# A change to a kernel

A Trainium2 kernel in raw Bass. Each change is traced through the code before it is run; then its result is given, and at the end why.

## The inputs

From the reference program:

~~~python
D_MODEL = 1024
BATCH = 1
SEQ = 256
DEPTH = 2
N_META = 16
A_HEADS = 8
A_HEAD_DIM = 64
KV_LATENT = 128
IDX_HEADS = 8
IDX_DIM = 64
TOPK_MAX = 256
Q_BLOCK = 128
R_HEADS = 4
R_QK_DIM = 64
R_V_DIM = 128
R_CHUNK = 128
ROPE_BASE = 10000.0
N_EXPERTS = 64
N_GROUPS = 8
TOP_GROUPS = 4
TOP_K = 8
D_EXPERT = 256
D_SHARED = 256
ROUTE_SCALE = 2.5
MOE_BLOCK = 128
DN_ALPHA = (2 * DEPTH) ** 0.25
DN_BETA = (8 * DEPTH) ** -0.25
EPS = 1e-6
IN_COLS = (A_HEADS * A_HEAD_DIM, KV_LATENT, IDX_HEADS * IDX_DIM, IDX_DIM, IDX_HEADS,
           R_HEADS * R_QK_DIM, R_HEADS * R_QK_DIM, R_HEADS * R_V_DIM, R_HEADS * R_V_DIM)
D_IN = sum(IN_COLS)
SPLIT_POINTS = tuple(int(v) for v in np.cumsum(IN_COLS)[:-1])
V_COL_START = SPLIT_POINTS[6]
V_COL_END = SPLIT_POINTS[7]
MIX_WIDTH = A_HEADS * A_HEAD_DIM + R_HEADS * R_V_DIM
kernel_name = "hymba_dsa_retnet_deepnorm_moe"
_drawn_inputs = setup_inputs
def setup_inputs(seed: int = 0) -> dict:
    key = jax.random.key(seed)
    ks = jax.random.split(key, 24)
    L = DEPTH
    def nrm(k, shape, scale):
        return jax.random.normal(k, shape, jnp.float32) * scale
    x = nrm(ks[0], (BATCH, SEQ, D_MODEL), 1.0)
    meta_tokens = nrm(ks[1], (N_META, D_MODEL), 1.0)
    w_in = nrm(ks[2], (L, D_MODEL, D_IN), D_MODEL ** -0.5)
    w_in = w_in.at[:, :, V_COL_START:V_COL_END].multiply(DN_BETA)
    w_uk = nrm(ks[3], (L, A_HEADS, A_HEAD_DIM, KV_LATENT), KV_LATENT ** -0.5)
    w_uv = nrm(ks[4], (L, A_HEADS, KV_LATENT, A_HEAD_DIM), KV_LATENT ** -0.5 * DN_BETA)
    kv_norm_w = 1.0 + nrm(ks[5], (L, KV_LATENT), 0.02)
    ret_norm_w = 1.0 + nrm(ks[6], (L, R_HEADS * R_V_DIM), 0.02)
    w_o = nrm(ks[7], (L, MIX_WIDTH, D_MODEL), MIX_WIDTH ** -0.5 * DN_BETA)
    ln1_g = 1.0 + nrm(ks[8], (L, D_MODEL), 0.02)
    ln1_b = nrm(ks[9], (L, D_MODEL), 0.02)
    w_router = nrm(ks[10], (L, D_MODEL, N_EXPERTS), D_MODEL ** -0.5)
    router_bias = nrm(ks[11], (L, N_EXPERTS), 0.01)
    w_gate = nrm(ks[12], (L, N_EXPERTS, D_MODEL, D_EXPERT), D_MODEL ** -0.5)
    w_up = nrm(ks[13], (L, N_EXPERTS, D_MODEL, D_EXPERT), D_MODEL ** -0.5)
    w_down = nrm(ks[14], (L, N_EXPERTS, D_EXPERT, D_MODEL), D_EXPERT ** -0.5 * DN_BETA)
    ws_gate = nrm(ks[15], (L, D_MODEL, D_SHARED), D_MODEL ** -0.5)
    ws_up = nrm(ks[16], (L, D_MODEL, D_SHARED), D_MODEL ** -0.5)
    ws_down = nrm(ks[17], (L, D_SHARED, D_MODEL), D_SHARED ** -0.5 * DN_BETA)
    ln2_g = 1.0 + nrm(ks[18], (L, D_MODEL), 0.02)
    ln2_b = nrm(ks[19], (L, D_MODEL), 0.02)
    return {"x": x, "meta_tokens": meta_tokens, "w_in": w_in, "w_uk": w_uk, "w_uv": w_uv,
            "kv_norm_w": kv_norm_w, "ret_norm_w": ret_norm_w, "w_o": w_o,
            "ln1_g": ln1_g, "ln1_b": ln1_b, "w_router": w_router, "router_bias": router_bias,
            "w_gate": w_gate, "w_up": w_up, "w_down": w_down,
            "ws_gate": ws_gate, "ws_up": ws_up, "ws_down": ws_down,
            "ln2_g": ln2_g, "ln2_b": ln2_b}
def setup_inputs(seed=0):
    import zlib
    import numpy as np
    out = dict(_drawn_inputs(seed))
    spreads = {}
    factors = {'kv_norm_w': 8.0, 'ret_norm_w': 3.068}
    for name, (base, spread) in spreads.items():
        noise = np.random.default_rng([zlib.crc32(name.encode()), seed]).standard_normal(out[name].shape)
        drawn = base * np.exp(spread * noise) if base else spread * noise
        out[name] = __import__('jax').numpy.asarray(drawn.astype(out[name].dtype))
    for name, factor in factors.items():
        out[name] = (out[name] * factor).astype(out[name].dtype)
    return out
~~~

## The kernel

This version passes the check below. Parts that the changes do not touch are left out, as marked.

~~~python
from contextlib import ExitStack
import numpy as np
import concourse.bass as bass
from concourse import mybir
F32 = mybir.dt.float32
I32 = mybir.dt.int32
ALU = mybir.AluOpType
ACT = mybir.ActivationFunctionType
AX = mybir.AxisListType.X
D = 1024
SEQ = 256
DEPTH = 2
# ... lines 13 to 18 left out
E, GROUPS, TOP_GROUPS = 64, 8, 4
F = 256
EPS = 1e-6
ALPHA = (2 * DEPTH) ** 0.25
ROUTE_SCALE = 2.5
KC = D // 128
# ... lines 25 to 29 left out
PAIRS = E // 2
LOADS = [[11] * 6 + [10] * 3, [11] * 5 + [10] * 4 + [1]]
TENTH = 9
def place(l, at, part):
    n = 3 * at + part
# ... lines 35 to 55 left out
        for name in names:
            at += 1
            t[name] = at
        tables.append(t)
    return tables
def with_meta(l, names, meta):
    return names + ([meta] if l == 0 else [])
PROJ_ORDER = [["v1", "v2", "v0", "ki", "ckv", "qi0", "qi1", "qi2", "qi3", "qa0", "qa1", "qa2", "qa3",
               "qk1", "qk2", "qk0"] + with_meta(l, ["g1", "g2"], "g0") for l in range(DEPTH)]
ON_DVE = ("ki", "qi1", "qi3")
PROJ = tally(PROJ_ORDER)
PROJ_ACT = tally([[n for n in row if n not in ON_DVE] for row in PROJ_ORDER])
PROJ_DVE = tally([[n for n in row if n in ON_DVE] for row in PROJ_ORDER])
PROJ_BANK = {"v1": 6, "v2": 5, "v0": 2, "ki": 3, "ckv": 4, "qi0": 0, "qi1": 1, "qi2": 2, "qi3": 3, "qa0": 0, "qa1": 1,
             "qa2": 2, "qa3": 3, "qk1": 0, "qk2": 1, "qk0": 0, "g1": 1, "g2": 0, "g0": 1}
FILL = [{2: ("qk2", 0, 4), 4: ("qk2", 4, 8), 6: ("qk0", 0, 8), 8: ("g1", 0, 4), 10: ("g1", 4, 8), 12: ("g2", 0, 4),
         14: ("g2", 4, 8)} for l in range(DEPTH)]
FILL[0][16] = ("g0", 0, 8)
EVENTS = ["start", (0, 0), (0, 1), (1, 0)]
TURN_ORDER = {"start": [1, 2, 0], (0, 0): [0, 1, 2], (0, 1): [1, 2, 0], (1, 0): [1, 2]}
TURN_BANKS = {"start": {1: (5, 7), 2: (0, 1), 0: (7,)}, (0, 1): {1: (5, 7), 2: (0, 1), 0: (7,)},
              (0, 0): {0: (6,), 1: (4, 5), 2: (2, 3)}, (1, 0): {1: (4, 5), 2: (2, 3)}}
TURNED = dict(zip(EVENTS, tally([[(n, half) for n in TURN_ORDER[e] for half in range(1 if n == 0 else 2)] for e in EVENTS])))
FEATURE_ACT = dict(zip(EVENTS, tally([[n for n in TURN_ORDER[e] if n for _ in range(1 if e == "start" else 4)]
                                      for e in EVENTS])))
FEATURE_DVE = dict(zip(EVENTS, tally([TURN_ORDER[e] for e in EVENTS])))
NORMS = [(0, 0), (0, 1), (1, 0), (1, 1)]
NORM_ORDER = dict(TURN_ORDER)
NORM_ORDER[(1, 1)] = [1, 2]
NORM = dict(zip(NORMS, tally([NORM_ORDER[i] for i in NORMS])))
NORM_HALF = dict(zip(NORMS[:3], tally([[n for n in NORM_ORDER[i] if n] for i in NORMS[:3]])))
HALVES = [[(1, 0), (1, 1), (2, 0), (2, 1)]] * DEPTH
MIXED = tally([([(0, 0)] if l == 0 else []) + HALVES[l] for l in range(DEPTH)])
SUM_ORDER = [HALVES[l] + ([(0, 0)] if l == 0 else []) for l in range(DEPTH)]
# ... lines 90 to 95 stand in the diff
RET_ORDER = [[1, 2, 0], [1, 2]]
RET = tally(RET_ORDER)
RET_ALL = [RET[l][RET_ORDER[l][-1]] for l in range(DEPTH)]
RET_BANK = {1: 4, 2: 5, 0: 6}
SCORE_BANK = [4, 5, 2, 3]
OUT_A_BANK = [0, 1, 7, 0]
ROT_BANK = {1: 2, 2: 3, 0: 6}
DEC = 256 + 128
JOBS = [with_meta(0, [], (0, None)) + [(2, h) for h in range(8)] + [(1, h) for h in range(8)],
        [(2, h) for h in range(8)] + [(1, h) for h in range(8)]]
JOB_BASE = [0, 17]
LATENT = [[(0, [0])] + [(g + 1, list(range(1 + 4 * g, 5 + 4 * g))) for g in range(4)],
          [(g + 1, list(range(4 * g, 4 * g + 4))) for g in range(4)]]
LATENT_BASE = [0, 5]
CONSTS = [("ident", 128), ("ones", 128), ("alpha", 128), ("cos", 96), ("sin", 96), ("decay", 4 * DEC), ("decay0", T),
          ("causal", 144 + 272), ("causal0", 16), ("iota_t", T), ("tri", 64), ("quarter", 1), ("gate_at", PAIRS)]
N_CONST = sum(n for _, n in CONSTS)
TENTH_AT = 384
def shape_constants():
    p = np.arange(128)
    c = {"ident": np.eye(128), "ones": np.ones((128, 128)), "alpha": ALPHA * np.eye(128)}
    half = R_QK // 2
    inv = (np.float32(10000.0) ** (-np.arange(half, dtype=np.float32) / np.float32(half))).astype(np.float32)
    cos, sin = np.zeros((128, 3, half)), np.zeros((128, 3, half))
    for n, (t0, w) in enumerate(CHUNKS):
        ang = ((t0 + p).astype(np.float32)[:, None] * inv).astype(np.float32).astype(np.float64)
        cos[:, n], sin[:, n] = np.cos(ang), np.sin(ang)
    c["cos"], c["sin"] = cos.reshape(128, -1), sin.reshape(128, -1)
    log_g = np.log1p(-np.exp(np.linspace(np.log(1.0 / 32), np.log(1.0 / 512), R_HEADS)))
    ahead = np.arange(T)[None, :] - p[:, None]
    fall = [np.where(ahead >= 0, np.exp(np.maximum(ahead, 0) * g) * R_QK ** -0.5, 0.0) for g in log_g]
    c["decay"] = np.concatenate([f[:, cols] for f in fall for cols in (slice(0, 256), slice(0, 128))], axis=1)
    c["decay0"] = np.concatenate([np.where(np.arange(32)[:, None] < META, f[0:32], 0.0) for f in fall], axis=0)
    c["causal"] = np.concatenate([np.where(np.arange(KEYS[n])[None, :] <= CHUNKS[n][0] + p[:, None], 0.0, NEG)
# ... lines 130 to 133 left out
    c["gate_at"] = E * FAR + 2 * np.arange(PAIRS)[None, :] + (p // 64)[:, None]
    c["quarter"] = (4 * FAR + p // 32)[:, None]
    return np.concatenate([np.asarray(c[n], np.float64) for n, _ in CONSTS], axis=1).astype(np.float32)
def decoder_kernel(nc, a, out):
    ctx = ExitStack()
    with ctx:
# ... lines 140 to 143 left out
        def per_layer(name):
            return [sem(f"{name}_{l}") for l in range(DEPTH)]
        bank = [ctx.enter_context(nc.psum_tensor(f"bank{i}", [128, 512], F32)) for i in range(8)]
        ln_gT = sb("ln_gT", [128, 2, DEPTH, KC])
        ln_bT = sb("ln_bT", [128, 2, DEPTH, KC])
# ... lines 149 to 214 left out
        mo = carve([("xg", XG_ROOM), ("xgT", 2 * 1024), ("slot7", 2048), ("selg", 2 * T), ("left", T),
# ... lines 216 to 219 left out
        mo.update({name: region[:, at:at + n] for name, at, n in
                   (("y", 12360, 2 * 1024), ("hsT", 14536, 2 * T), ("list", 15080, CAP), ("idf", 15144, PAIRS), ("gsel", 15176, 2))})
        HIDDEN_AT = 4096
        mo.update({name: arena[:, HIDDEN_AT + j * F:HIDDEN_AT + (j + 1) * F] for j, name in enumerate(("sg", "ha", "h", "h2"))})
# ... lines 224 to 236 left out
        xgT = mo["xgT"].rearrange("p (b k s) -> p b k s", b=2, k=KC)
# ... lines 238 to 243 left out
        hidden = [mo["hid0"], mo["selg"][:, 0:F], mo["selg"][:, F:2 * F]]
        hsT = mo["hsT"].rearrange("p (j t) -> p j t", j=2)
        BEST_AT = 7472 + 192 + T + 2 * 192
        gate_up = {1: mo["hsT"][:, 0:2 * F], 2: region[:, BEST_AT:BEST_AT + 2 * F]}
        wsd = mx["lat"][:, 0:2048].rearrange("p (j n) -> p j n", j=2)
        wsgu = region[:, XG_ROOM:XG_ROOM + 4096].rearrange("p (k n) -> p k n", k=KC)
        rank_i = sb("rank_i", [128, 5 * PAIRS], I32)
# ... lines 251 to 359 left out
        gates_used = per_layer("gates_used")
        gu_done = per_layer("gu_done")
        ht_done = per_layer("ht_done")
        y_done = per_layer("y_done")
        scattered = per_layer("scattered")
        sig_ready = per_layer("sig_ready")
        y_ready = per_layer("y_ready")
        selg_ready = per_layer("selg_ready")
        ha_ready = per_layer("ha_ready")
        h_ready = per_layer("h_ready")
        xt_ready = per_layer("xt_ready")
# ... lines 371 to 400 left out
        def _(sp):
            def load_in(l, s, k0=0, k1=KC, arrived=None):
                src = w_in_v[l:l + 1, :, k0:k1, IN_COLS[s][0]:IN_COLS[s][1]].rearrange("l p k n -> (l p) k n")
                sp.dma_start(in_slot(s)[:, k0:k1, :], src).then_inc(arrived or w_in_in[s], 16)
# ... lines 405 to 411 left out
            def load_part(l, p, at, part, freed=None, user=None):
                s = place(l, at, part)[0]
                if freed is not None:
                    used, per = ((gates_used[l], 1), (gu_done[l], 1), (y_done[l], 2))[part if user is None else user]
                    sp.wait_ge(used, per * freed)
                src = (gate_v, up_v, down_v)[part][bass.ds(l * PAIRS + p, 1)].rearrange("o p e n -> (o p) e n")
# ... lines 418 to 422 left out
            def load_tenth_half(l, e):
                src = gate_v[bass.ds(l * PAIRS + 3, 1)].rearrange("o p e n -> (o p) e n")
                sp.dma_start(slot(TENTH)[e], src[:, e, :]).then_inc(slot_in[TENTH], 16)
            def load_next_in(l, rounds, skipped=False):
                for s in range(6):
                    used, per = ((gates_used[l - 1], 1), (gu_done[l - 1], 1), (y_done[l - 1], 2))[s % 3]
                    sp.wait_ge(used, per * (rounds * PAIRS + PAIRS - 1 + s // 3))
# ... lines 430 to 449 left out
            for l in range(DEPTH):
# ... lines 451 to 468 left out
                sp.dma_start(wsgu[:, :, 0:F], wsg_v[l:l + 1].rearrange("l p (k n) -> (l p) k n", k=KC)).then_inc(ws_gate_up_in, 16)
                sp.dma_start(wsgu[:, :, F:2 * F], wsu_v[l:l + 1].rearrange("l p (k n) -> (l p) k n", k=KC)).then_inc(ws_gate_up_in, 16)
# ... lines 471 to 495 left out
                def load_shifted(r):
                    for n in range(10, 19):
                        load_part(l, n // 3, n // 3, n % 3, r * PAIRS + (n - 10) // 3 + 1, user=(n - 10) % 3)
                    for n in range(19, 27):
                        load_part(l, n // 3, n // 3, n % 3, r * PAIRS + n // 3 - 2)
                def load_pairs(r):
                    if l == 1:
                        load_shifted(r)
                    with sp.Fori(3 if l else 1, PAIRS // 3) as i:
                        for group in range(3):
                            for part in range(3):
                                load_part(l, i * 3 + group, (9 if l else 3) + group, part, r * PAIRS + i * 3 + group - 2)
                    for p in range(PAIRS - 2, PAIRS):
                        for part in range(3):
                            load_part(l, p, p, part, r * PAIRS + p - 2)
                load_pairs(0)
                with sp.If(most > CAP):
                    with sp.Fori(1, ROUNDS) as r:
                        for p in range(3):
                            for part in range(3):
                                load_part(l, p, p, part, r * PAIRS)
                        if l == 1:
                            load_part(l, 3, 3, 0, r * PAIRS)
                        load_pairs(r)
                    if l + 1 < DEPTH:
                        load_next_in(l + 1, EXTRA)
                if l + 1 < DEPTH:
# ... lines 523 to 530 left out
        def _(pe):
            ident = k["ident"]
            mm = pe.matmul
# ... lines 534 to 551 left out
                pe.wait_ge(hT_dve, FEATURE_DVE[event][n])
            own = ident[0:64, 0:64].rearrange("p (q e) -> p e q", e=2)
            def turn_list_half(half):
                for e in range(2):
                    b = 2 * e + half
                    last = mm(bank[7][:, PAIRS * (b + 1):PAIRS * (b + 2)], mo["quads"][0:64, 128 * half:128 * half + 128],
                              own[:, e, :], start=True, stop=True)
                return last
            def turn_list_rest():
                for e in range(2):
                    mm(bank[7][64 * e:64 * e + 64, 0:PAIRS], mo["list"][0:64, :], own[:, e, :], start=True, stop=True)
                return turn_list_half(1)
            def turn_lists(l, r):
                hold_here(pe, quads_ready[l], r + 2)
                turn_list_half(0)
                turn_list_rest().then_inc(list_turned[l], 1)
            def scatter(l, u, n, half, stop=False):
                if n == 0:
                    for q, o in enumerate(meta_quads(SUM_BANKS[0][0], 256)):
                        last = mm(o, selg[:, u, 0:META], y_sb[:, u, q * 256:(q + 1) * 256], start=False, stop=stop,
                                  skip_group_check=True)
                else:
                    t0, w = CHUNKS[n]
                    last = mm(bank[SUM_BANKS[n][half]][0:w, :], selg[:, u, t0:t0 + w], y_sb[:, u, half * 512:(half + 1) * 512],
                              start=False, stop=stop, skip_group_check=True)
                return last
            h_split = mo["h"].rearrange("p (f j) -> p j f", j=2)
            def round_(l, r, shared_piece=None):
                def pair(p, u, at, i=0, opens=False):
                    def arrived(part):
                        s, turn = place(l, at, part)
                        if s == TENTH:
                            pe.wait_ge(slot_in[s], r * 32 + 32)
                        else:
# ... lines 586 to 607 stand in the diff
                            scatter(l, 1 - u, 0, 0)
# ... lines 609 to 614 stand in the diff
                    pe.wait_ge(h_ready[l], r * 32 + p + 1)
                    for j in range(2):
# ... lines 617 to 623 stand in the diff
                    w = arrived(2).rearrange("p e (j n) -> p e j n", j=2)
                    for half in range(2):
                        for j in range(2):
                            for e in range(2):
                                last = mm(bank[6 + half][64 * e:64 * e + 64, :],
                                          mo["h2"][:, j * 128 + 64 * e:j * 128 + 64 * e + 64],
                                          w[:, e, j, half * 512:(half + 1) * 512], start=(j == 0), stop=(j == 1))
                        last.then_inc(y_done[l], 1)
                def six_pairs(i, lead=0):
                    for at in range(2, 8):
                        pair((i + lead) * 6 + at, at % 2, 6 * lead + at, i)
                pair(0, 0, 0, opens=True)
                pair(1, 1, 1)
                if l:
                    six_pairs(0)
                with pe.Fori(0, PAIRS // 6 - 1 - l) as i:
                    six_pairs(i, l)
                six_pairs(PAIRS // 6 - 1 - l, l)
            def last_sums(l, r, done):
                pe.wait_ge(selg_ready[l], r * 32 + 32)
                for at, (n, half) in enumerate(SUM_ORDER[l]):
                    if at < 2:
                        pe.wait_ge(y_ready[l], r * 64 + 63 + at)
                    scatter(l, 1, n, half, stop=True).then_inc(done, 1)
            def close_sums(l, done, value):
                hold_here(pe, done, value)
                pe.sem_inc(scattered[l], 1)
            def layer(l):
                before = "start" if l == 0 else (l - 1, 1)
                lo = FIRST[l]
                def evacuated(name):
                    if name in ON_DVE:
                        pe.wait_ge(proj_dve, PROJ_DVE[l][name])
                    else:
                        pe.wait_ge(proj_act, PROJ_ACT[l][name])
                def project_tokens(name, k0=0, k1=KC):
# ... lines 660 to 662 left out
                    for kk in range(k0, k1):
                        if name == "v1" and kk == 4:
                            pe.wait_ge(v_rest_in, l * 16 + 16)
                            pe.wait_ge(hT_dve, FEATURE_DVE[before][1])
                        elif name == "v1" and kk < 4 and (l or kk == 0):
                            pe.wait_ge(hT_act, FEATURE_ACT[before][1] - (3 - kk if l else 0))
                        if n:
                            last = mm(bank[b][0:w, :], hT[:, kk, t0:t0 + w], in_slot(s)[:, kk, :], start=(kk == 0), stop=(kk == KC - 1))
                        else:
                            for q, o in enumerate(meta_quads(b, 128, 32)):
                                last = mm(o, hT[:, kk, 0:32], in_slot(s)[:, kk, q * 128:(q + 1) * 128],
                                          start=(kk == 0), stop=(kk == KC - 1))
                    if k1 == KC:
                        last.then_inc(proj_done, 1)
                def project_features(name, s, at, width, t0):
                    for kk in range(KC):
                        last = mm(bank[PROJ_BANK[name]][0:width, 0:T - t0], in_slot(s)[:, kk, at:at + width], hT[:, kk, t0:T],
                                  start=(kk == 0), stop=(kk == KC - 1))
# ... lines 681 to 715 left out
                def index_scores(n, first, h0=0, h1=I_HEADS):
                    t0, w = CHUNKS[n]
                    for h in range(h0, h1):
# ... lines 719 to 734 left out
                        mm(bank[4 + m % 4][:, 0:KEYS[n]], qiT[r:r + 64, h // 2, t0:t0 + w], keys[r:r + 64, 0:KEYS[n]],
# ... lines 736 to 745 left out
                for h in range(A_HEADS):
# ... lines 747 to 753 left out
                    mm(bank[4 + h % 4][:, 0:T - lo], wuk[r:r + 64, h // 2, :], qaT[r:r + 64, h // 2, lo:T],
# ... lines 755 to 758 left out
                def logits(m):
# ... lines 760 to 768 left out
                    mm(bank[2 + m % 2][:, 0:KEYS[n]], q, ckvT[:, 0:KEYS[n]], start=True, stop=True).then_inc(logits_done, 1)
# ... lines 770 to 778 left out
                def out_latent(at, group, members):
# ... lines 780 to 783 left out
                    for j in range(n + 1):
                        w = CHUNKS[j][1]
                        last = mm(bank[7 - group % 2][:, 0:cols], ckv[0:w, j, :], pT[0:w, group % 2, j, 0:cols],
# ... lines 787 to 823 left out
                for h in range(R_HEADS):
                    r, c = 64 * (h % 2), h // 2
                    last = mm(bank[RET_BANK[0]][32 * h:32 * h + 32, 0:T - lo], qkT[r:r + 64, 2 + c, 0:32], qkT[r:r + 64, c, lo:T],
# ... lines 827 to 829 left out
                for c in range(2):
                    for q0, k0, at, w in ((16, 16, 0, 256), (144, 144, 256, 128)):
                        for e in range(2):
                            r, b = 64 * e, SCORE_BANK[2 * c + e]
                            last = mm(bank[b][:, at:at + w], qkT[r:r + 64, 2 + c, k0:k0 + 128], qkT[r:r + 64, c, q0:T],
# ... lines 835 to 839 left out
                for h in range(A_HEADS):
# ... lines 841 to 843 left out
                    last = mm(bank[OUT_A_BANK[h // 2]][r:r + 64, 0:T - lo], wuv[:, h, :], latT[:, h, lo:T], start=True, stop=True)
                    if h % 2:
                        last.then_inc(out_a_done, 1)
                def ret_values(n):
                    t0, w = CHUNKS[n]
                    b = bank[RET_BANK[n]]
                    if n == 0:
                        for h in range(R_HEADS):
                            rows = slice(32 * h, 32 * h + 32)
                            last = mm(b[rows, 0:128], decayed0[rows, 0:32], v_tok[rows, 0, h * 128:(h + 1) * 128], start=True, stop=True)
                    else:
                        hold_here(pe, ret_decayed, l * 5 + 1 + n)
                        mm(b[:, :], decayed0[:, t0 - lo:t0 - lo + 128], v_tok[:, 0, :], start=True, stop=False, skip_group_check=True)
                        for h in range(R_HEADS):
                            vs = slice(h * 128, (h + 1) * 128)
                            hold_here(pe, ret_decayed, l * 5 + 2 + h)
                            last = mm(b[:, vs], decayed[:, h, (n - 1) * 128:n * 128], v_tok[:, 1, vs], start=False, stop=(n == 1),
                                      skip_group_check=True)
                            if n == 2:
                                last = mm(b[:, vs], decayed[:, h, 256:384], v_tok[:, 2, vs], start=False, stop=True,
# ... lines 864 to 876 left out
                def project_out(n, half, kks):
                    t0, w = CHUNKS[n]
                    for kk in kks:
                        wo = ring[:, 1 + kk // 4, :].rearrange("p (k n) -> p k n", k=4)
                        if n == 0:
                            for q, o in enumerate(meta_quads(OUT_BANKS[0][0], 256)):
                                last = mm(o, mixT[kk][:, 0:w], wo[:, kk % 4, q * 256:(q + 1) * 256],
                                          start=(kk == 0), stop=(kk == KC - 1))
                        else:
                            last = mm(bank[OUT_BANKS[n][half]][0:w, :], mixT[kk][:, t0:t0 + w],
                                      wo[:, kk % 4, half * 512:(half + 1) * 512], start=(kk == 0), stop=(kk == KC - 1))
# ... lines 888 to 908 left out
                def router(t0, t1):
                    for kk in range(KC):
                        last = mm(bank[4][0:E, t0:t1], wr3[:, kk, :], hT[:, kk, t0:t1], start=(kk == 0), stop=(kk == KC - 1))
                    last.then_inc(router_sums, 1)
                def turn_scores(ns, part):
                    pe.wait_ge(router_copied, l * 2 + part + 1)
# ... lines 915 to 918 left out
                def shared(n, k0=0, k1=KC):
                    t0, w = CHUNKS[n]
                    for kk in range(k0, k1):
                        if n:
                            last = mm(bank[7 - n][0:w, :], hT[:, kk, t0:t0 + w], wsgu[:, kk, :], start=(kk == 0), stop=(kk == KC - 1))
                        else:
                            for q in range(4):
                                last = mm(bank[7][32 * q:32 * q + META, 256:384], hT[:, kk, 0:META],
                                          wsgu[:, kk, q * 128:(q + 1) * 128], start=(kk == 0), stop=(kk == KC - 1))
# ... lines 928 to 957 left out
                for n in QUERIES[l]:
                    last = mm(bank[4][:, 448:512], k["ones"][0:CHUNKS[n][1], :], ch[0:CHUNKS[n][1], n, :],
# ... lines 960 to 964 left out
                def open_sums(n, halves=(0, 1)):
                    t0, w = CHUNKS[n]
                    if n == 0:
                        for q, o in enumerate(meta_quads(SUM_BANKS[0][0], 256)):
                            last = mm(o, k["alpha"][0:w, 0:w], h_tok[0:w, 0, q * 256:(q + 1) * 256], start=True, stop=False,
                                      skip_group_check=True)
                    else:
                        for half in halves:
                            b = SUM_BANKS[n][half]
                            last = mm(bank[b][:, :], k["alpha"], h_tok[:, n, half * 512:(half + 1) * 512], start=True, stop=False,
                                      skip_group_check=True)
                    return last
                def shared_down(n, pieces):
                    t0, w = CHUNKS[n]
                    pe.wait_ge(shared_ready, SHARED[l][n])
                    for at in pieces:
# ... lines 981 to 985 left out
                        for o, c0, cols in parts:
                            last = mm(o, hsT[:, j, t0:t0 + w], wsd[:, j, c0:c0 + cols], start=False, stop=False,
# ... lines 988 to 1032 left out
                if l + 1 < DEPTH:
# ... lines 1034 to 1042 left out
            for _ in range(5):
                mm(bank[2][:, 0:128], ident, ident, start=True, stop=True)
            layer(0)
        @block.scalar
        def _(act):
            def copy(o, i, s):
                act.activation(o, i, ACT.Copy).then_inc(s, 1)
            def rows_to_features(event, n):
# ... lines 1051 to 1057 left out
                for kk in range(4):
                    act.activation(hT[:, kk, t0:t0 + w], b[:, kk * w:(kk + 1) * w], ACT.Identity,
                                   scale=ln_gT[:, ph, l, kk:kk + 1], bias=ln_bT[:, ph, l, kk:kk + 1]).then_inc(hT_act, 1)
            def normalise(l, ph, n):
                act.wait_ge(ln_shift_ready, NORM[(l, ph)][n])
                w = CHUNKS[n][1]
                scale, bias = ln_rstd[0:w, n:n + 1], ln_shift[0:w, n:n + 1]
                if n:
                    src = h_tok[:, n, 0:512] if ph == 0 else bank[SUM_BANKS[n][0]][:, :]
                    last = act.activation(xhat[ph][:, n, 0:512], src, ACT.Identity, scale=scale, bias=bias)
                elif ph == 0:
                    last = act.activation(xhat[ph][0:w, 0, :], h_tok[0:w, 0, :], ACT.Identity, scale=scale, bias=bias)
                else:
                    for q, o in enumerate(meta_quads(SUM_BANKS[0][0], 256)):
                        last = act.activation(xhat[ph][0:w, 0, q * 256:(q + 1) * 256], o, ACT.Identity, scale=scale, bias=bias)
                last.then_inc(xhat_act, 1)
            def layer_norm(l, ph, between=None):
                act.wait_ge(ln_cols_in, 64)
                order = NORM_ORDER[(l, ph)]
                for j, n in enumerate(order):
                    features_first = ph == 0 or j == 1
                    if not features_first:
                        normalise(l, ph, n)
                    if j and order[j - 1]:
                        rows_to_features((l, ph), order[j - 1])
                    if features_first:
                        normalise(l, ph, n)
                if between:
                    between()
                if order[-1]:
                    rows_to_features((l, ph), order[-1])
            def round_(l, r):
                def two_pairs(i, first=False, final=False):
                    for u in range(2):
# ... lines 1092 to 1099 stand in the diff
                            act.wait_ge(y_done[l], r * 64 + p * 2 + half + 1)
                            act.activation(y_sb[:, u, half * 512:(half + 1) * 512], bank[6 + half][:, :], ACT.Copy)\
                                .then_inc(y_ready[l], 1)
                two_pairs(0, first=True)
                with act.Fori(1, PAIRS // 2 - 1) as i:
                    two_pairs(i)
                two_pairs(PAIRS // 2 - 1, final=True)
            rows_to_features("start", 1)
            rows_to_features("start", 2)
            for l in range(DEPTH):
                lo = FIRST[l]
                jobs, jb = JOBS[l], JOB_BASE[l]
                def proj(name):
                    act.wait_ge(proj_done, PROJ[l][name])
                    b = bank[PROJ_BANK[name]]
                    dst = {"v": v_tok, "qk": rot, "g": gate}.get(name[:-1])
                    if dst is not None:
                        n = int(name[-1])
                        if n:
                            last = act.activation(dst[:, n, :], b[:, :], ACT.Copy)
                        elif name == "g0":
                            last = act.activation(gate[:, 0, 0:R_V], b[:, 0:R_V], ACT.Copy)
                        elif name == "v0":
                            act.wait_ge(v_zero, l + 1)
                            for q, o in enumerate(meta_quads(PROJ_BANK[name], 128, 32)):
                                last = act.activation(v_tok[32 * q:32 * q + 32, 0, q * 128:(q + 1) * 128], o, ACT.Copy)
                        else:
                            for q, o in enumerate(meta_quads(PROJ_BANK[name], 128)):
                                last = act.activation(dst[0:META, 0, q * 128:(q + 1) * 128], o, ACT.Copy)
                        last.then_inc(proj_act, 1)
                    elif name == "ckv":
                        copy(ckvF, b[:, 0:T], proj_act)
                    else:
                        copy((qiT if name[:2] == "qi" else qaT)[:, int(name[-1]), lo:T], b[:, 0:T - lo], proj_act)
                for name in ("v1", "v2", "v0", "ckv", "qi0"):
# ... lines 1135 to 1201 left out
                def gate_sigmoid(n):
# ... lines 1203 to 1206 left out
                    act.activation(sg_tmp[0:w, 0:cols], gate[0:w, n, 0:cols], ACT.Sigmoid).then_inc(gate_sig, 1)
# ... lines 1208 to 1219 left out
                def router_rows(t0, t1, part):
                    act.wait_ge(router_sums, l * 2 + part + 1)
                    copy(mo["logitT"][0:E, t0:t1], bank[4][0:E, t0:t1], router_copied)
                def scores(ns, part):
                    act.wait_ge(router_done, l * 2 + part + 1)
                    act.wait_ge(moe_clear, l + 1)
                    for n in ns:
                        w = CHUNKS[n][1]
                        act.activation(rows3["score"][0:w, n, :], bank[7][0:w, n * E:(n + 1) * E], ACT.Sigmoid).then_inc(score_ready, 1)
# ... lines 1229 to 1235 left out
                def shared_gate(n):
# ... lines 1237 to 1239 left out
                    if n:
                        act.activation(hidden[n], bank[7 - n][:, 0:F], ACT.Sigmoid)
# ... lines 1242 to 1244 left out
                    else:
                        for q in range(2):
                            last = act.activation(hidden[0][0:w, q * 128:(q + 1) * 128], bank[7][32 * q:32 * q + w, 256:384], ACT.Sigmoid)
# ... lines 1248 to 1265 left out
                if l + 1 < DEPTH:
# ... lines 1267 to 1272 left out
        def _(dve):
# ... lines 1274 to 1279 left out
            def rows_to_features(event, n):
# ... lines 1281 to 1298 left out
                for kk in range(4, KC):
                    last = dve.tensor_scalar(hT[:, kk, t0:t0 + w], src[:, kk - 4, :], ln_gT[:, ph, l, kk:kk + 1],
                                             ln_bT[:, ph, l, kk:kk + 1], ALU.mult, ALU.add)
# ... lines 1302 to 1416 left out
            list_halves = mo["list"][0:64, :].rearrange("p (h s) -> p h s", h=2)
            list_groups = mo["list"][0:64, :].rearrange("p (h g i) -> p h g i", h=2, g=8)
            ids = rank_i[:, 0:4 * PAIRS].rearrange("p (e h q) -> p e h q", e=2, h=2)
            turned_ids = bank[7][:, PAIRS:5 * PAIRS].rearrange("p (e h q) -> p e h q", e=2, h=2)
# ... lines 1421 to 1438 left out
            def read_lists(l, r, extra):
# ... lines 1440 to 1443 left out
                dve.scalar_tensor_tensor(rank_i[:, 4 * PAIRS:5 * PAIRS], bank[7][:, 0:PAIRS], -float(E), k["gate_at"], ALU.mult, ALU.add)\
                    .then_inc(ids_ready[l], 1)
                dve.tensor_scalar(mo["idf"], bank[7][:, 0:PAIRS], -1.0, None, ALU.mult).then_inc(idf_ready[l], 1)
                dve.wait_ge(idf_ready[l], r + 1)
            def round_(l, r, extra, shared_hidden=None):
                lo = FIRST[l]
                def turn_block(u, b):
                    return dve.transpose(xgT[:, u, :, 32 * b:32 * b + 32],
                                         xg[:, u, b, :].rearrange("s (p k) -> s k p", k=KC))
                def turned(q, u, arrived, first=False):
                    dve.wait_ge(gathered[u][l], r * 1280 + arrived * 80)
                    if not first:
                        dve.wait_ge(gu_done[l], r * 32 + q - 1)
                    for b in range(4):
                        last = turn_block(u, b)
                    last.then_inc(xt_ready[l], 1)
                def first_turned():
                    for half in range(2):
                        dve.wait_ge(first_rows_in[half], l * 32 + 32)
                        for e in range(2):
                            last = turn_block(0, 2 * e + half)
                    last.then_inc(xt_ready[l], 1)
                if extra:
                    hold_here(dve, gather_over[l], r)
                    make_lists(l, r)
                    repeat_lists(l, r)
                read_lists(l, r, extra)
                if shared_hidden:
                    dve.wait_ge(hid_ready, SHARED[l][2])
                    if l == 0:
                        shared_hidden()
                if shared_hidden:
                    dve.wait_ge(hid_turned, SHARED[l][2])
                else:
                    dve.wait_ge(gu_done[l], r * 32)
                if extra:
                    turned(0, 0, 0, first=True)
                else:
                    first_turned()
                def two_pairs(i, first=False, final=False):
                    for u in range(2):
                        p = i * 2 + u
                        rows_last = first and u == 0
                        if not (rows_last or (final and u == 1)):
                            turned(p + 1, 1 - u, i + 1)
                        if rows_last:
                            dve.wait_ge(first_gate_in, l * 16 + 16)
                        else:
                            dve.wait_ge(scattered[l], r * 32 + p)
# ... lines 1493 to 1499 stand in the diff
                        dve.wait_ge(ha_ready[l], r * 32 + p + 1)
                        dve.tensor_tensor(mo["h"], mo["ha"], bank[5][:, F:2 * F], ALU.mult).then_inc(h_ready[l], 1)
                        dve.wait_ge(ht_done[l], r * 32 + p + 1)
                        dve.tensor_copy(mo["h2"], bank[7][:, 0:F]).then_inc(ht_ready[l], 1)
                        if rows_last:
                            turned(p + 1, 1 - u, i + 1, first=True)
                two_pairs(0, first=True)
                with dve.Fori(1, PAIRS // 2 - 1) as i:
                    two_pairs(i)
                two_pairs(PAIRS // 2 - 1, final=True)
            step(dve.memset(ssq[:], 1.0))
            step(dve.memset(ret_mv[:], 1.0))
            after_steps()
            for n in (1, 2, 0):
                rows_to_features("start", n)
            for l in range(DEPTH):
                lo = FIRST[l]
                jobs, jb = JOBS[l], JOB_BASE[l]
                dve.wait_ge(proj_done, PROJ[l]["ki"])
                step(dve.tensor_copy(kdT[64:128, :], bank[3][0:64, 0:T]))
                dve.tensor_copy(kwT[0:72, :], bank[3][0:72, 0:T]).then_inc(proj_dve, 1)
                dve.wait_ge(wi_turned, l + 1)
                dve.tensor_scalar(wi[:, 1:3, :], bank[6][:, 72:216].rearrange("p (c n) -> p c n", c=2)[:, :, 64:72],
                                  I_HEADS ** -0.5, None, ALU.mult).then_inc(wi_ready, 1)
                def proj(name):
                    dve.wait_ge(proj_done, PROJ[l][name])
                    dve.tensor_copy(qiT[:, int(name[-1]), lo:T], bank[PROJ_BANK[name]][:, 0:T - lo]).then_inc(proj_dve, 1)
                dve.wait_ge(ckv_ssq, l * 3 + 3)
                dve.tensor_scalar(ckv_var[:, :], ssq[:, :], 1.0 / LAT, EPS, ALU.mult, ALU.add).then_inc(ckv_var_ready, 1)
                proj("qi1")
                dve.wait_ge(small_mix, l * 64 + 64)
                dve.wait_ge(ckv_rstd_ready, l + 1)
                for n, (t0, w) in enumerate(CHUNKS):
                    dve.scalar_tensor_tensor(ckv[0:w, n, :], bank[7][0:w, n * 128:(n + 1) * 128], ckv_rstd[0:w, n:n + 1],
# ... lines 1534 to 1632 left out
                part = {n: s3[n][:, own_chunks, :] for n in s3}
# ... lines 1634 to 1637 left out
                step(dve.tensor_tensor(part["biased"], part["score"], rbias[:, :].unsqueeze(1).to_broadcast([128, nq, E]), ALU.add))
# ... lines 1639 to 1643 left out
                step(dve.tensor_tensor(part["grp"], cubes["best2"][:, :, :, 0], cubes["best2"][:, :, :, 1], ALU.add))
                after_steps()
                other = part["grp"].unsqueeze(2).to_broadcast([128, nq, 8, 8])
                own = part["grp"].unsqueeze(3).to_broadcast([128, nq, 8, 8])
# ... lines 1648 to 1656 left out
                step(dve.tensor_reduce(part["rank"], cubes["gt"], AX, ALU.add))
                after_steps()
                step(dve.tensor_scalar(part["rank"], part["rank"], TOP_GROUPS - 0.5, NEG, ALU.is_gt, ALU.mult))
                after_steps()
                step(dve.tensor_tensor(cubes["biased"], cubes["biased"], part["rank"].unsqueeze(3).to_broadcast([128, nq, 8, 8]),
# ... lines 1662 to 1668 left out
                dve.tensor_scalar(part["chosen"], part["picked"], -2e38, None, ALU.is_le).then_inc(chosen_ready, 1)
                dve.wait_ge(chosen_ready, l + 1)
                step(dve.tensor_tensor(part["tmp"], part["score"], part["chosen"], ALU.mult))
                after_steps()
                gsum, ginv = mo["gsum"][:, own_chunks], mo["ginv"][:, own_chunks]
                step(dve.tensor_reduce(gsum, part["tmp"], AX, ALU.add))
# ... lines 1675 to 1677 left out
                dve.scalar_tensor_tensor(gates[:, own_chunks, :], part["tmp"], ROUTE_SCALE,
# ... lines 1679 to 1706 left out
                if l + 1 < DEPTH:
# ... lines 1708 to 1711 left out
        def _(pool):
# ... lines 1713 to 1745 left out
            def gather(q, b, arrived):
                at = b * PAIRS + q
                pool.indirect_dma_start(out=xg[:, q % 2, b, :], out_offset=None, in_=h_rows,
                                        in_offset=bass.IndirectOffsetOnAxis(ap=rank_i[:, at:at + 1], axis=0),
                                        bounds_check=4 * T - 1, oob_is_err=False).then_inc(arrived, 16)
            def gather_gates(q, arrived):
                at = 4 * PAIRS + q
                pool.indirect_dma_start(out=mo["gsel"][:, q % 2:q % 2 + 1], out_offset=None, in_=g_rows,
                                        in_offset=bass.IndirectOffsetOnAxis(ap=rank_i[:, at:at + 1], axis=0),
                                        bounds_check=T * E - 1, oob_is_err=False).then_inc(arrived, 16)
            def round_(l, r, extra):
                if extra:
                    hold_here(pool, ids_ready[l], r * 2 + 3)
                for q in range(PAIRS):
# ... lines 1760 to 1768 left out
                    if q >= 2:
                        hold_here(pool, xt_ready[l], r * 32 + q - 1)
                    for b in range(4):
                        gather(q, b, gathered[u][l])
                    if q >= 2:
                        hold_here(pool, selg_ready[l], r * 32 + q - 1)
# ... lines 1775 to 1787 left out
            for l in range(DEPTH):
# ... lines 1789 to 1829 left out
                if l + 1 < DEPTH:
                    load_ln(l, "ln2_g", "ln2_b")
                for n in (1, 2):
                    pool.wait_ge(shared_sig, SHARED[l][n])
                    step(pool.tensor_tensor(hidden[n], hidden[n], gate_up[n][:, 0:F], ALU.mult))
                    after_steps()
                    pool.tensor_tensor(hidden[n], hidden[n], gate_up[n][:, F:2 * F], ALU.mult).then_inc(hid_ready, 1)
# ... lines 1837 to 1844 left out
                with pool.If(most > CAP):
                    with pool.Fori(1, ROUNDS) as r:
                        round_(l, r, True)
                    hold_here(pool, gates_used[l], ROUNDS * PAIRS)
                pool.wait_ge(gates_used[l], PAIRS - 2)
                if l + 1 < DEPTH:
# ... lines 1851 to 1854 left out
                for n in NORM_ORDER[(l, 1)]:
                    rstd(l, 1, n)
                    if l + 1 == DEPTH and n == 1:
# ... lines 1858 to 1862 left out
                if l + 1 < DEPTH:
# ... lines 1864 to 1884 left out
~~~

## The check

Each version is built for the chip and then run in the instruction-level simulator with its race detector on. The run must end, and the outputs must be finite and agree with the reference within bounds. A version can fail by a data race, a semaphore race, a deadlock, NaN or inf, wrong values, a read of memory that it has not written, or a refusal by the build. The simulator fills memory that was never written with NaN and refuses most reads of bytes that still belong to an earlier tile.

## Change 1, to the kernel above

~~~diff
--- before.py
+++ after.py
@@ -90,6 +90,7 @@
 SUMMED = tally(SUM_ORDER)
 OUT_BANKS = [(7,), (2, 3), (0, 1)]
 SUM_BANKS = [(4,), (0, 1), (2, 3)]
+GATE_BANK = [5, 4]
 EXTRA_SUMS = [EXTRA * len(row) for row in SUM_ORDER]
 SCORED = [3, 5]
 SHARED = tally([[1, 2] + ([0] if l == 0 else []) for l in range(DEPTH)])
@@ -586,22 +587,8 @@
                             earlier = ROUNDS * LOADS[0][s] if l else 0
                             pe.wait_ge(slot_in[s], (earlier + r * LOADS[l][s] + i * 2 + turn) * 16 + 16)
                         return slot(s)
-                    weights = arrived(0)
-                    pe.wait_ge(xt_ready[l], r * 32 + p + 1)
-                    if not opens:
-                        pe.wait_ge(h_ready[l], r * 32 + p)
-                    for part in range(2):
-                        if part == 1:
-                            weights = arrived(1)
-                        w = weights if isinstance(weights, list) else [weights[:, e, :] for e in range(2)]
-                        w = [x.rearrange("p (k f) -> p k f", k=KC) for x in w]
-                        for kk in range(KC):
-                            for e in range(2):
-                                last = mm(bank[5][64 * e:64 * e + 64, part * F:(part + 1) * F],
-                                          xgT[:, u, kk, 64 * e:64 * e + 64], w[e][:, kk, :],
-                                          start=(kk == 0), stop=(kk == KC - 1))
-                        last.then_inc((gates_used[l], gu_done[l])[part], 1)
-                    if not opens:
+                    closes = l + 1 == DEPTH and isinstance(p, int) and p == PAIRS - 1
+                    def earlier_sums():
                         pe.wait_ge(y_ready[l], r * 64 + p * 2)
                         pe.wait_ge(selg_ready[l], r * 32 + p)
                         if l == 0:
@@ -609,6 +596,27 @@
                         scatter(l, 1 - u, 1, 0)
                         scatter(l, 1 - u, 1, 1)
                         scatter(l, 1 - u, 2, 0)
+                    weights = arrived(0)
+                    pe.wait_ge(xt_ready[l], r * 32 + p + 1)
+                    if not opens:
+                        pe.wait_ge(h_ready[l], r * 32 + p)
+                    for part in range(2):
+                        if part == 1:
+                            if closes:
+                                earlier_sums()
+                                scatter(l, 1 - u, 2, 1).then_inc(scattered[l], 1)
+                            weights = arrived(1)
+                        w = weights if isinstance(weights, list) else [weights[:, e, :] for e in range(2)]
+                        w = [x.rearrange("p (k f) -> p k f", k=KC) for x in w]
+                        for kk in range(KC):
+                            for e in range(2):
+                                last = mm(bank[5 if part else GATE_BANK[l]][64 * e:64 * e + 64, part * F:(part + 1) * F],
+                                          xgT[:, u, kk, 64 * e:64 * e + 64], w[e][:, kk, :],
+                                          start=(kk == 0), stop=(kk == KC - 1))
+                        last.then_inc((gates_used[l], gu_done[l])[part], 1)
+                    if not opens:
+                        if not closes:
+                            earlier_sums()
                     elif shared_piece:
                         for piece in range(3):
                             shared_piece(piece)
@@ -617,7 +625,8 @@
                         last = pe.transpose(bank[7][:, j * 128:(j + 1) * 128], h_split[:, j, :], ident)
                     last.then_inc(ht_done[l], 1)
                     if not opens:
-                        scatter(l, 1 - u, 2, 1).then_inc(scattered[l], 1)
+                        if not closes:
+                            scatter(l, 1 - u, 2, 1).then_inc(scattered[l], 1)
                     elif shared_piece:
                         shared_piece(3).then_inc(scattered[l], 1)
                     pe.wait_ge(ht_ready[l], r * 32 + p + 1)
@@ -1092,8 +1101,11 @@
                         p = i * 2 + u
                         if not (first and u == 0):
                             act.wait_ge(ha_ready[l], r * 32 + p)
-                        act.wait_ge(gu_done[l], r * 32 + p + 1)
-                        act.activation(mo["sg"], bank[5][:, 0:F], ACT.Sigmoid).then_inc(sig_ready[l], 1)
+                        if GATE_BANK[l] == 5:
+                            act.wait_ge(gu_done[l], r * 32 + p + 1)
+                        else:
+                            act.wait_ge(gates_used[l], r * 32 + p + 1)
+                        act.activation(mo["sg"], bank[GATE_BANK[l]][:, 0:F], ACT.Sigmoid).then_inc(sig_ready[l], 1)
                         if not (first and u == 0):
                             act.wait_ge(scattered[l], r * 32 + p)
                         for half in range(2):
@@ -1493,7 +1505,7 @@
                         dve.tensor_scalar(selg[:, u, lo:T], k["iota_t"][:, lo:T], mo["idf"][:, bass.ds(p, 1)],
                                           mo["gsel"][:, u:u + 1], ALU.is_equal, ALU.mult).then_inc(selg_ready[l], 1)
                         dve.wait_ge(sig_ready[l], r * 32 + p + 1)
-                        dve.tensor_tensor(mo["ha"], mo["sg"], bank[5][:, 0:F], ALU.mult).then_inc(ha_ready[l], 1)
+                        dve.tensor_tensor(mo["ha"], mo["sg"], bank[GATE_BANK[l]][:, 0:F], ALU.mult).then_inc(ha_ready[l], 1)
                         dve.wait_ge(gu_done[l], r * 32 + p + 1)
                         if not (first and u == 0):
                             dve.wait_ge(ht_done[l], r * 32 + p)
~~~

### Trace

1. The diff, in order.
 - `GATE_BANK = [5, 4]`: new constant, one bank per layer.
 - PE `pair`: `closes` and `earlier_sums()` are new. The waits on `y_ready` and `selg_ready`, and the scatters into banks 0, 1 and 2, move into the function.
 - PE `pair`: the gate matmuls (part 0) go to `bank[GATE_BANK[l]]` columns 0:256; the up matmuls stay in bank 5 columns 256:512. When `closes`, `earlier_sums()` and `scatter(l, 1 - u, 2, 1)`, with the `scattered` increment, come between gate and up.
 - PE after the transposes: the (2,1) scatter is skipped when `closes`.
 - ACT: the sigmoid reads the gate bank; in layer 1 it waits on `gates_used` instead of `gu_done`.
 - DVE: `ha` reads the gate bank.

2. Which trip closes? For l=1, `six_pairs(0)` gives p=2..7. The loop `Fori(0, 3)` gives 8..25 with a symbolic p, so `isinstance(p, int)` is false there. `six_pairs(3, 1)` gives (3+1)*6+2..7 = 26..31, plain ints. Exactly p=31 closes, with u=1. In layer 0, `l + 1 == DEPTH` is false, so its order is unchanged: gate, up, sums, transposes, last scatter. Its bank is still 5 and its wait still `gu_done`.

3. Does any bank 4 use in layer 1 clash during the rounds? `SUM_BANKS[0]` is bank 4, but `SUM_ORDER[1]` is `HALVES[1]`, with n of 1 and 2 only, in banks 0..3. `scatter(l, 1 - u, 0, 0)` sits under `if l == 0`. The y results take banks 6 and 7, and the h transposes take bank 7. So bank 4 holds no open sum in layer 1. The gate's `start=(kk == 0)` clears the written bits of the bank and the quadrants written, which by the Trainium skill's PSUM page reaches that bank only, so the sums in 0..3 keep theirs.

4. Is bank 4 quiet when pair 0 of layer 1 first writes it? The earlier printed users are:
 - The `router` matmuls, copied out by ACT in `router_rows`. The copy precedes the turned scores, the gates, the lists and the gathers.
 - The ones/`ch` matmuls into columns 448:512, which feed the counts. DVE reads those before it turns the round's rows, and PE's `pe.wait_ge(xt_ready[l], r * 32 + p + 1)` needs the turned rows.
 The shared projections use banks 6 and 5 for n=1 and 2. The bank that holds the transposed shared hidden values, and the lines that evacuate it, are left out; no printed line puts them in bank 4. That part stays unsettled.

5. Can a gate write overtake a reader of the previous pair? In pair p, PE waits `h_ready >= r*32+p`. DVE increments `h_ready` after `ha`, which waited `sig_ready`. At p=1, h_ready=1 means that sigmoid 0, ha 0 and h 0 are finished, so bank 4 (sigmoid, ha) and bank 5 (h) both have no reader left. At p=31 the value is 31, with the same chain. In an extra round at p=0, `opens` skips the part 0 wait by name only for the call `pair(0, 0, 0, opens=True)`. Pair 31 of the prior round waited `h_ready` 32 before its transposes, so all readers were done by then.

6. Does the sigmoid see complete gate sums? `gates_used` is attached to the last gate matmul (kk=7, e=1). The skill's TensorE page says that matmuls start and complete in program order, so value p+1 covers all sixteen. ACT waits `r * 32 + p + 1`: 1 for p=0, 17 for p=16, 32 for p=31. PE alone increments the semaphore, one per pair. The count agrees.

7. Do PE and a reader now overlap in a bank? While ACT reads bank 4 and DVE multiplies from bank 4, PE writes bank 5 columns 256:512. These are different banks. DVE reads bank 5 for `h` only after `gu_done >= r*32+p+1`. In layer 0 gate and up share bank 5, and there ACT still waits for `gu_done`, so no collision arises.

8. What did the old `gu_done` wait carry besides this? The sigmoid overwrites `mo["sg"]`; its reader ha(p-1) is covered by `ha_ready >= r*32+p`. For u=0 in the first trip of an extra round that wait is skipped, but the gate matmuls follow pair 31's `h_ready` wait, which covers its ha. DVE's write of `mo["ha"]` must follow the read by h(p-1): `sig_ready` p+1 follows `gates_used` p+1, which follows PE's wait on `h_ready` p. That order holds through completions, without relying on DVE's queue. The first read of layer 1 shared hidden data in the arena is before this, as before.

9. Can pair 31 deadlock on `earlier_sums()` placed before the up matmuls? It needs `y_ready >= r*64+62` and `selg_ready >= r*32+31`. The 62nd y copy is pair 30's second half. ACT issues it before sigmoid 31, and it needs `y_done` 62, which PE gave in pair 30, and `scattered >= 30`, given in pair 29. `selg_ready` 31 is the write for p=30, needing `scattered` 30 and, just before it, the turn of pair 31's rows, which pair 31 already awaited as `xt_ready` 32. None depends on `gu_done` 32. ACT's next y copy, for pair 31, waits `scattered` 31, already given. No cycle.

10. Are the moved scatters ordered? They read slot 1-u=0 of `y_sb` and `selg`, written for pair 30. `y_ready` 62 covers both halves, so `scatter(..., 2, 1)` is covered as much as the other three. They write banks 0..3, accumulating with start=False. The transposes into bank 7 still come after the `y_ready` wait, so pair 30's y in bank 7 has been read.

11. Does the earlier 32nd `scattered` increment release anybody too soon? Within the round, DVE and ACT wait at most r*32+31. In an extra round DVE's p=0 waits r*32, for overwriting `selg` slot 0, whose last reader is the moved scatter that carries the increment. The rows are separately guarded by `dve.wait_ge(gu_done[l], r * 32)`. Slot 1 is read by `last_sums`; `close_sums` supplies its own increment on PE after that. There is one increment per pair either way, so totals stay the same.

12. Are weight slots freed early? SP waits `gates_used`, `gu_done` and `y_done`, whose places after their own matmuls are unchanged. `arrived(1)` merely comes after the sums in pair 31; its load depends on earlier pairs' releases. This closes.

13. Weighing: no printed line leads to a failure. The riskiest new access is the gate write into bank 4 in layer 1 beside earlier or current users. It is closed for the previous pair by `pe.wait_ge(h_ready[l], r * 32 + p)` and for the router and counts by `xt_ready`; only the unprinted shared-hidden evacuation leaves doubt, as a possible PSUM conflict. The forecast is a pass.

Verdict before the run: it passes the check (chance of passing: 85 in 100).

### Result

The version passed the check. It also gave the right result on a Trainium2 chip.

## Why change 1 passed

A near version failed with a data race:

~~~text
PsumBankConflict: PSUM bank conflict (core 0): Activation READ(bank5) and the earlier PE WRITE(bank5) both use PSUM bank 5, partitions 0-31, and nothing orders them: the earlier instruction is PE instruction #4133 and engine Activation is only synchronized with PE instructions through #4124.
Prior Instruction I-4168 :  PE Matmult out=[dt.float32@bank5_set+256:[[512, 64], [1, 256]]] in=[dt.float32@ring_set+12800:[[24576, 128], [1, 256]], dt.float32@arena_set+9088:[[22528, 128], [1, 64]]] start_tensor_calc=False stop_tensor_calc=False tile_size=(128, 64) tile_position=(0, 0) 
[cut]
~~~

From that version to this one:

~~~diff
--- before.py
+++ after.py
@@ -91,4 +91,5 @@
 OUT_BANKS = [(7,), (2, 3), (0, 1)]
 SUM_BANKS = [(4,), (0, 1), (2, 3)]
+GATE_BANK = [5, 4]
 EXTRA_SUMS = [EXTRA * len(row) for row in SUM_ORDER]
 SCORED = [3, 5]
@@ -610,5 +611,5 @@
                         for kk in range(KC):
                             for e in range(2):
-                                last = mm(bank[5][64 * e:64 * e + 64, part * F:(part + 1) * F],
+                                last = mm(bank[5 if part else GATE_BANK[l]][64 * e:64 * e + 64, part * F:(part + 1) * F],
                                           xgT[:, u, kk, 64 * e:64 * e + 64], w[e][:, kk, :],
                                           start=(kk == 0), stop=(kk == KC - 1))
@@ -1101,9 +1102,9 @@
                         if not (first and u == 0):
                             act.wait_ge(ha_ready[l], r * 32 + p)
-                        if l + 1 == DEPTH and final and u == 1:
+                        if GATE_BANK[l] == 5:
+                            act.wait_ge(gu_done[l], r * 32 + p + 1)
+                        else:
                             act.wait_ge(gates_used[l], r * 32 + p + 1)
-                        else:
-                            act.wait_ge(gu_done[l], r * 32 + p + 1)
-                        act.activation(mo["sg"], bank[5][:, 0:F], ACT.Sigmoid).then_inc(sig_ready[l], 1)
+                        act.activation(mo["sg"], bank[GATE_BANK[l]][:, 0:F], ACT.Sigmoid).then_inc(sig_ready[l], 1)
                         if not (first and u == 0):
                             act.wait_ge(scattered[l], r * 32 + p)
@@ -1505,5 +1506,5 @@
                                           mo["gsel"][:, u:u + 1], ALU.is_equal, ALU.mult).then_inc(selg_ready[l], 1)
                         dve.wait_ge(sig_ready[l], r * 32 + p + 1)
-                        dve.tensor_tensor(mo["ha"], mo["sg"], bank[5][:, 0:F], ALU.mult).then_inc(ha_ready[l], 1)
+                        dve.tensor_tensor(mo["ha"], mo["sg"], bank[GATE_BANK[l]][:, 0:F], ALU.mult).then_inc(ha_ready[l], 1)
                         dve.wait_ge(gu_done[l], r * 32 + p + 1)
                         if not (first and u == 0):
~~~

The easiest place to break is the layer 1 sigmoid. On PE it now waits only for `act.wait_ge(gates_used[l], r * 32 + p + 1)`, so it can run while PE is still issuing the up matmuls. `bank[5 if part else GATE_BANK[l]]` keeps this right: with `GATE_BANK[1]` equal to 4, the gate sums lie in bank 4 and the up sums in bank 5. ACT and the DVE `ha` product read bank 4. DVE reads bank 5 for `h` only after `gu_done`. Layer 0 shares bank 5 and keeps the `gu_done` wait. Reuse of bank 4 is held by `pe.wait_ge(h_ready[l], r * 32 + p)`, since `h_ready` follows `ha`, which follows the sigmoid.

The near version released only the last layer's final sigmoid on `gates_used`, but left the gate sums in bank 5. Its message names an Activation read of bank 5 against a PE write at `bank5_set+256`, 64 by 256, which is an up matmul. Activation was synchronized with PE only through #4124, and the write is #4133. The reader's instruction is cut; it is likely pair 31's sigmoid. Different columns did not help, because the message's rule, and the PSUM page's, counts bank and 32-partition quadrant. DVE's `ha` read of bank 5 had the same exposure there, though the message does not name it.

The trace in hindsight. The forecast was right. Step 7 decided it, with steps 5 and 6 for reuse and completeness.

Step 11 is false in "In an extra round DVE's p=0 waits r*32, for overwriting `selg` slot 0": p=0 takes the `rows_last` branch and waits on `first_gate_in`. The printed r*32 wait is the one on `gu_done`, and in layer 1 pair 31's up matmuls now follow the moved scatters. Step 11 is also false in "There is one increment per pair either way": an extra round's pair 0 makes none, and the previous `close_sums` supplies it.

Step 4's list of the earlier printed users of bank 4 is incomplete: `bank[4 + m % 4]`, `bank[4 + h % 4]` and `TURN_BANKS[(1, 0)]` also name bank 4 in layer 1, ahead of the router. Step 4 left the shared-hidden use of bank 4 open; the runs met no conflict there. Step 8's remark on the arena's shared data rested on lines left out.

To carry over. When a wait is loosened so that ACT or DVE reads one matmul result while PE still writes the next, check that the two lie in different PSUM banks (or quadrants), not merely different columns, and that the new bank's previous readers are awaited before its reuse.
